# A change to a kernel

A Trainium2 kernel in raw Bass. Each change is traced through the code before it is run; then its result is given, and at the end why.

## The inputs

From the reference program:

~~~python
D_MODEL = 1024
BATCH = 1
SEQ = 256
DEPTH = 1
N_BRANCH = 4
BRANCH_W = D_MODEL // 2
DN_HEADS = 4
DN_DK = BRANCH_W // DN_HEADS
DN_DV = BRANCH_W // DN_HEADS
DN_CHUNK = 64
CONV_W = 4
GM_GROUPS = 4
GM_CH = BRANCH_W // GM_GROUPS
GM_CHUNK = 128
SW_HEADS = 8
SW_KV_HEADS = 2
SW_HD = BRANCH_W // SW_HEADS
SW_WINDOW = 128
SW_BLOCK = 128
MEM_LEN = 256
XM_HEADS = 4
XM_HD = BRANCH_W // XM_HEADS
EPS = 1e-6
NEG_INF = -1e30
IN_SPLITS = [
    3 * BRANCH_W,
    BRANCH_W,
    DN_HEADS,
    DN_HEADS,
    2 * BRANCH_W,
    BRANCH_W,
    SW_HEADS * SW_HD,
    SW_KV_HEADS * SW_HD,
    SW_KV_HEADS * SW_HD,
    BRANCH_W,
    XM_HEADS * XM_HD,
    BRANCH_W,
    N_BRANCH * D_MODEL,
]
D_IN = sum(IN_SPLITS)
DEPTH_2 = 2
N_MIXERS = 2
RMS_EPS = 1e-6
FFN_HIDDEN = 2816
Q_BLOCK = 128
NEG = -1e30
MLA_HEADS = 16
MLA_Q_LORA = 384
MLA_KV_LORA = 256
MLA_NOPE = 64
MLA_ROPE = 32
MLA_V = 64
ROPE_THETA = 10000.0
NSA_HEADS = 16
NSA_GROUPS = 4
NSA_QK = 64
NSA_V = 64
def setup_inputs(seed=0):
    out = dict(first_inputs(seed))
    for name, value in second_inputs(seed + 1).items():
        if name != "x":
            out[name + "_2"] = value
    return out
def setup_inputs(seed=0):
    import zlib
    import numpy as np
    out = dict(_drawn_inputs(seed))
    spreads = {}
    factors = {'norm_mem': 5.956,
     'sinks': 6.086,
     'ffn_norm_a_2': 8.0,
     'mix_norm_2': 8.0,
     'ffn_norm_b_2': 8.0,
     'final_norm_2': 32.648,
     'mla_q_norm_2': 8.0,
     'mla_kv_norm_2': 8.0,
     'nsa_cmp_pos_k_2': 22.44,
     'nsa_cmp_pos_v_2': 30.912,
     'rel_bias_2': 4.884}
    for name, (base, spread) in spreads.items():
        noise = np.random.default_rng([zlib.crc32(name.encode()), seed]).standard_normal(out[name].shape)
        drawn = base * np.exp(spread * noise) if base else spread * noise
        out[name] = __import__('jax').numpy.asarray(drawn.astype(out[name].dtype))
    for name, factor in factors.items():
        out[name] = (out[name] * factor).astype(out[name].dtype)
    return out
~~~

## The kernel

This version passes the check below. Parts that the changes do not touch are left out, as marked.

~~~python
import numpy as np
from contextlib import ExitStack
import concourse.bass as bass
from concourse import mybir
F32 = mybir.dt.float32
F32R = mybir.dt.float32r
ALU = mybir.AluOpType
ACT = mybir.ActivationFunctionType
AX = mybir.AxisListType
P = 128
S = 256
TT = S // P
D = 1024
KC = D // P
TW = 2048
CW = TW // KC
SLOTS = 3
EPS = 1e-6
NEG = -1e30
FFN = 2816
FT = FFN // CW
BW = 512
NBR = 4
DN_H = 4
SW_H, SW_KV, SW_D, SW_WIN = 8, 2, 64, 128
XM_H = 4
MLA_H, MLA_QL, MLA_KVL, MLA_N, MLA_R, MLA_V = 16, 384, 256, 64, 32, 64
NSA_H, NSA_G, NSA_D = 16, 4, 64
NSA_R = NSA_H // NSA_G
CMP_L, CMP_ST = 32, 16
NCMP = (S - CMP_L) // CMP_ST + 1
BUCKETS = 32
PAIRS = TT * DN_H
# ... lines 34 to 40 left out
        for half in range(2):
# ... lines 42 to 51 left out
def ffn_names(f):
    t = [f"f{f}g0", f"f{f}u0"]
    for i in range(1, FT):
        t += [f"f{f}g{i}", f"f{f}u{i}", f"f{f}d{i - 1}"]
    return t + [f"f{f}d{FT - 1}"]
PLAN = plan()
USED = {"ba": KC * P, "ng": KC * P, "uq0": 1536, "uq1": 1536, "uq2": 1536, "uq3": 1536}
TILE = {n: i for i, n in enumerate(PLAN)}
NT = len(PLAN)
PLAIN = [n for n in PLAN if n[0] not in "fu" and n[:4] != "gate" and n != "pad"]
UNIT = {n: i for i, n in enumerate(PLAIN)}
VEC = {}
# ... lines 64 to 68 left out
NVEC = _at
ROW = {}
# ... lines 71 to 74 left out
NROW = _at
LEVELS = 7
CON = {}
# ... lines 78 to 82 left out
NCON = _at
def constants():
# ... lines 85 to 87 left out
    def put(name, a):
        con[:, CON[name]:CON[name] + a.shape[1]] = a
# ... lines 90 to 97 left out
    half = MLA_R // 2
# ... lines 99 to 101 left out
    rope[64:96] = np.tile(np.cos(ang), (2, 1))
# ... lines 103 to 118 left out
def lay_out(a):
    def cols(w, c0, n=CW):
        k = w.shape[0] // P
        return w[:, c0:c0 + n].reshape(k, P, n).transpose(1, 0, 2).reshape(P, k * n)
    def narrow(w, c0, n):
        return cols(np.concatenate([w[:, c0:c0 + n], np.zeros((D, P - n), np.float32)], axis=1), 0, P)
# ... lines 125 to 138 left out
    def put(name, t):
        stream[TILE[name], :, :t.shape[1]] = t
# ... lines 141 to 170 left out
    last = np.concatenate([win_m[:, 512:640], np.zeros((D, 64), np.float32), rope, rope[:, 16:],
                           rope[:, :16]], axis=1)
# ... lines 173 to 192 left out
    for name, v in (("onorm", a["dn_norm"][0]), ("gmn", a["gm_norm"][0]), ("bs", a["spatial_b"][0].reshape(-1)),
                    ("dtb", np.tile(a["dt_bias"][0], TT)), ("alog", np.tile(a["a_log"][0], TT)),
# ... lines 195 to 213 left out
def build(nc, A, out):
    ctx = ExitStack()
    with ctx:
        def sb(name, shape, dt=F32):
            return ctx.enter_context(nc.sbuf_tensor(name, shape, dt))
        def sem(name):
            return ctx.enter_context(nc.semaphore(name))
        raw = [sb(f"raw{i}", [P, TW]) for i in range(SLOTS)]
        high = [sb(f"high{i}", [P, TW], F32R) for i in range(SLOTS)]
        low = [sb(f"low{i}", [P, TW], F32R) for i in range(SLOTS)]
        x = sb("x", [P, TT, D])
        xs = sb("xs", [P, TT, D])
        nth = sb("nth", [P, KC, S], F32R)
        ntl = sb("ntl", [P, KC, S], F32R)
        vec = sb("vec", [P, NVEC])
        row = sb("row", [P, NROW])
        con = sb("con", [P, NCON])
        small = sb("small", [P, 1000])
        SCR = 14336
        scr = sb("scr", [P, SCR])
        with nc.sbuf_tensor("yth", [P, NBR, 4, S], F32R) as yth, \
                nc.sbuf_tensor("ytl", [P, NBR, 4, S], F32R) as ytl:
            pass
        hth = sb("hth", [P, 2, S], F32R)
        htl = sb("htl", [P, 2, S], F32R)
        late = sb("late", [P, 7168])
        ps = [ctx.enter_context(nc.psum_tensor(f"ps{i}", [P, 512], F32)) for i in range(8)]
        line = nc.dram_tensor("bias_by_distance", (NSA_H, 2 * S), F32).ap()
        def carve(memory, sizes, base=0):
            got, at = {}, base
            for name, size in sizes:
                got[name] = memory[:, at:at + size]
                at += size
            assert at <= memory.shape[1], (at, sizes)
            return got
        def c_(name, w):
            return con[:, CON[name]:CON[name] + w]
        ident, upto, before, ones = (c_(n, P) for n in ("ident", "upto", "before", "ones"))
        causal, window = c_("causal", 256), c_("window", 256)
        used_small = [0]
        def tiny(w):
            used_small[0] += w
            assert used_small[0] <= 1000
            return small[:, used_small[0] - w:used_small[0]]
        def r3(ap, a):
            return ap.rearrange("p (a b) -> p a b", a=a)
        def vcol(name, c):
            return vec[:, VEC[name] + c:VEC[name] + c + 1]
        def rowof(name, w):
            return row[:, ROW[name]:ROW[name] + w]
        at_buf = carve(scr, [("s", 1024), ("p", 1024)])
        at_s = [at_buf["s"][:, 0:512], at_buf["s"][:, 512:1024], xs[:, 0, 0:512]]
        at_p = [at_buf["p"][:, 512 * i:512 * i + 512] for i in range(2)]
        xm = carve(scr, [("k", 1024), ("v", 1024), ("q", 1024), ("z", 1024), ("y", 1024)], 2048)
        sw = carve(scr, [("q", 1024), ("k", 1024), ("v", 256), ("z", 1024), ("y", 1024)], 7168)
        gm = carve(scr, [("u", 1024), ("z", 1024), ("v", 1024), ("w", 512), ("wt", 512), ("sq", 1024)], 2048)
        dn = carve(scr, [("cin", 3108), ("cact", 3072), ("tok", 3072), ("kb", 1024), ("rw", 512),
                         ("kt", 1024), ("qt", 1024), ("qgt", 512), ("kd", 512)])
        mg = carve(scr, [("sg", 2048), ("prod", 2048), ("m", 2048), ("o", 2048), ("post", 1024)])
        ff = carve(scr, [("sg", 512), ("h", 512)])
        ml = carve(scr, [("buf", 2048), ("q", 4096), ("k", 4096), ("v", 2048), ("y", 2048)])
        mlc = carve(late, [("c", 1280), ("rot", 512), ("kr", 512)])
        ns = carve(scr, [("buf", 2048), ("q", 2048), ("ks", 2048), ("vs", 512), ("vw", 512), ("xk", 1024),
                         ("xv", 1024), ("bias", 4096)])
        ns_xk_at = 2048 + 2048 + 2048 + 512 + 512
        ns["kw"] = scr[:, ns_xk_at:ns_xk_at + 2048]
        nl = carve(late, [("w1", 4096), ("y", 2048), ("vc", 1024)])
        nt_ = carve(late, [("hot", 512), ("tbl", 16), ("line", 512)], 4096)
        sems = {}
        def s_(name):
            if name not in sems:
                sems[name] = ctx.enter_context(nc.semaphore(name))
            return sems[name]
        raw_here = [s_(f"raw_here{i}") for i in range(SLOTS)]
        w_high, w_low, w_used = s_("w_high"), s_("w_low"), s_("w_used")
        bank_done = [s_("bank_done0"), s_("bank_done1")]
        def val(base, i):
            return base if i is None else i[0] * i[1] + base
        def by(i, step):
            return None if i is None else (i, step)
        def split_high(act, t, i=None):
            act.wait_ge(raw_here[t % SLOTS], val(16 * (t // SLOTS + 1), by(i, 16)))
            if t >= SLOTS:
                act.wait_ge(w_used, val(t - SLOTS + 1, by(i, SLOTS)))
            n = TW if i is not None else USED.get(PLAN[t], TW)
            nc.scalar.activation(high[t % SLOTS][:, 0:n], raw[t % SLOTS][:, 0:n], ACT.Copy).then_inc(w_high, 1)
        def split_low(dve, t, i=None):
            dve.wait_ge(w_high, val(t + 1, by(i, SLOTS)))
            n = TW if i is not None else USED.get(PLAN[t], TW)
            nc.vector.tensor_tensor(low[t % SLOTS][:, 0:n], raw[t % SLOTS][:, 0:n],
                                    high[t % SLOTS][:, 0:n].bitcast(F32), ALU.subtract).then_inc(w_low, 1)
        def plain_free(name):
            return UNIT[name] // 2
        def bank_of(name):
            return 4 + UNIT[name] % 2
        class Chain:
            def __init__(self, eng, name):
                self.eng, self.sem, self.n = eng, s_(name), 0
            def mark(self, ins):
                ins.then_inc(self.sem, 1)
                self.n += 1
            def link(self, ins):
                self.mark(ins)
                self.eng.wait_ge(self.sem, self.n)
            def join(self):
                self.eng.wait_ge(self.sem, self.n)
        as3 = lambda ap, n: ap.rearrange("p (t c) -> p t c", t=n)
        TURNS = {
# ... lines 322 to 337 left out
        def turn_banks(name):
            n = TURNS[name][1]
            return [(b, turn_at[name] + b + 1, range(2 * b, min(2 * b + 2, n))) for b in range((n + 1) // 2)]
        def pe_turn(pe, name, waits={}):
            src = TURNS[name][0]
            for b, count, chunks in turn_banks(name):
                if b in waits:
                    pe.wait_ge(*waits[b])
                for c in chunks:
                    for t in range(TT):
                        at = 256 * (c - 2 * b) + P * t
                        last = nc.tensor.transpose(ps[b][:, at:at + P], src[:, t, P * c:P * c + P], ident)
                last.then_inc(turned, 1)
# ... lines 351 to 378 left out
        def turn_done(name):
            return turn_at[name] + len(turn_banks(name))
        x_ready = s_("x_ready")
        UPDATES = ["post", "ffn0", "mla", "ffn1", "ffn2", "nsa", "ffn3"]
        NORM_OF = {"f0": "post", "mx0": "ffn0", "f1": "mla", "f2": "ffn1", "mx1": "ffn2", "f3": "nsa",
                   "final": "ffn3"}
        def updated(name, t=TT - 1):
            return TT * UPDATES.index(name) + t + 1
        NORMS = ["mem", "pre", "post", "f0", "mx0", "f1", "f2", "mx1", "f3", "final"]
# ... lines 388 to 394 left out
        norm_sum, norm_mean, norm_root, norm_scaled = (s_(n) for n in ("norm_sum", "norm_mean", "norm_root",
                                                                      "norm_scaled"))
        def act_norm(act, name):
            src = norm_src.get(name, x)
            for t in range(TT):
                if name == "mem":
                    act.wait_ge(mem_here[t], 16)
                if name == "pre":
                    act.wait_ge(x_here, 16)
                if name in NORM_OF:
                    act.wait_ge(x_ready, updated(NORM_OF[name], t))
                nc.scalar.activation(xs[:, t, :], src[:, t, :], ACT.Square,
                                     accum_out=norm_ss[name][:, t:t + 1]).then_inc(norm_sum, 1)
        def pool_norm(pool, name):
            n = NORMS.index(name)
            for t in range(TT):
                pool.wait_ge(norm_sum, TT * n + t + 1)
                nc.gpsimd.tensor_scalar(norm_ms[name][:, t:t + 1], norm_ss[name][:, t:t + 1], 1.0 / D, EPS, ALU.mult,
                                        ALU.add).then_inc(norm_mean, 1)
                pool.wait_ge(norm_mean, TT * n + t + 1)
                nc.gpsimd.tensor_tensor(norm_rs[name][:, t:t + 1], norm_ms[name][:, t:t + 1], power[:, 0:1],
                                        ALU.pow).then_inc(norm_root, 1)
        def dve_norm(dve, name, gain=None, tiles=range(TT)):
            n = NORMS.index(name)
            src = norm_src.get(name, x)
            for t in tiles:
                dve.wait_ge(norm_root, TT * n + t + 1)
                root = norm_rs[name][:, t:t + 1]
                if gain is None:
                    ins = nc.vector.tensor_scalar(xs[:, t, :], src[:, t, :], root, None, ALU.mult)
                else:
                    ins = nc.vector.scalar_tensor_tensor(out=xs[:, t, :], in0=src[:, t, :], scalar=root, in1=gain,
                                                         op0=ALU.mult, op1=ALU.mult)
                ins.then_inc(norm_scaled, 1)
        def pe_norm(pe, name):
            n = NORMS.index(name)
            for t in range(TT):
                pe.wait_ge(norm_scaled, TT * n + t + 1)
                for b, _, chunks in turn_banks(name):
                    for c in chunks:
                        at = 256 * (c - 2 * b) + P * t
                        last = nc.tensor.transpose(ps[b][:, at:at + P], xs[:, t, P * c:P * c + P], ident)
                    if t == TT - 1:
                        last.then_inc(turned, 1)
        def split_product(out_, stat, mov, first, last):
            nc.tensor.matmul(out_, stat[0], mov[0], start=first, stop=False, skip_group_check=True)
            nc.tensor.matmul(out_, stat[0], mov[1], start=False, stop=False, skip_group_check=True)
            return nc.tensor.matmul(out_, stat[1], mov[0], start=False, stop=last, skip_group_check=True)
        def slot(t, k, w):
            return [h[t % SLOTS][:, 0:k * w].rearrange("p (k w) -> p k w", k=k) for h in (high, low)]
        def weights_here(pe, t, i=None):
            pe.wait_ge(w_low, val(t + 1, by(i, SLOTS)))
        def turned_chunk(pe, name, k):
            if isinstance(name, dict):
                if k in name:
                    pe.wait_ge(*name[k])
            elif name is not None and k % 2 == 0:
                pe.wait_ge(turn_low, turn_at[name] + k // 2 + 1)
        def by_feature(out_, wt, col, act_, ks, k0=0, pe=None, after=None):
            for k in range(ks):
                turned_chunk(pe, after, k)
                last = split_product(out_, [w[:, k, col:col + P] for w in wt],
                                     [a[:, k0 + k, :] for a in act_], k == 0, k == ks - 1)
            return last
        def by_token(out_, wt, col, n, act_, ks, t, k0=0, pe=None, after=None):
            for k in range(ks):
                turned_chunk(pe, after, k)
                last = split_product(out_, [a[:, k0 + k, P * t:P * t + P] for a in act_],
                                     [w[:, k, col:col + n] for w in wt], k == 0, k == ks - 1)
            return last
        NT_ = (nth, ntl)
        def pe_plain(pe, name, kind, after=None):
            t, out_ = TILE[name], ps[bank_of(name)]
            weights_here(pe, t)
# ... lines 469 to 487 left out
            else:
                last = by_feature(out_[:, 0:S], slot(t, KC, P), 0, NT_, KC)
            last.then_inc(w_used, 1)
        def read_bank(eng, name):
            eng.wait_ge(w_used, TILE[name] + 1)
            return ps[bank_of(name)]
        def bank_read(name, ins):
            ins.then_inc(bank_done[UNIT[name] % 2], 1)
        def wait_bank(eng, name):
            eng.wait_ge(bank_done[UNIT[name] % 2], UNIT[name] // 2 + 1)
        def padded(k, g, odd):
            return k[:, S * (2 * g + odd):S * (2 * g + odd) + S]
        UNITS = []
# ... lines 501 to 525 left out
        RING = 6
        at_mx, at_nm, at_sum, at_inv, at_sinkexp = ([tiny(TT) for _ in range(RING)] for _ in range(5))
        neg_sink = tiny(SW_H)
        def cols_of(u, t):
            return slice(0, 256) if t == 1 else slice(256, 384 if u["causal"] else 512)
        def pe_units(pe, first, n):
            def scores(a):
                u = UNITS[a]
                if a >= 2:
                    pe.wait_ge(at_max if u["causal"] and UNITS[a - 2]["causal"] else at_exp, a - 1)
                for t in (1, 0):
                    c = cols_of(u, t)
                    last = nc.tensor.matmul(ps[a % 2][:, c], u["q"][:, P * t:P * t + P],
                                            u["k"][:, 0:c.stop - c.start], start=True, stop=True)
                last.then_inc(at_scored, 1)
            def turn_probs(a):
                u = UNITS[a]
                pe.wait_ge(at_exp, a + 1)
                if a >= 2:
                    pe.wait_ge(at_copied[a % 2], a // 2)
                for c in range(0, cols_of(u, 0).stop, P):
                    last = nc.tensor.transpose(ps[2 + a % 2][:, c:c + P], at_s[a % 3][:, c:c + P], ident)
                last.then_inc(at_turned, 1)
# ... lines 549 to 569 left out
        def copy_probs(eng, a):
            w = cols_of(UNITS[a], 0).stop
            eng.wait_ge(at_turned, a + 1)
            if a >= 2:
                eng.wait_ge(at_out, a - 1)
            if a % 2 == 0:
                ins = nc.scalar.activation(at_p[0][:, 0:w], ps[2][:, 0:w], ACT.Copy)
            else:
                ins = nc.scalar.activation(at_p[1][:, 0:w], ps[3][:, 0:w], ACT.Copy)
            ins.then_inc(at_copied[a % 2], 1)
        def act_units(act, first, n, sinks=False):
            for a in range(first, first + n + 2):
                if a - 2 >= first:
                    copy_probs(act, a - 2)
                if a < first + n:
# ... lines 585 to 598 left out
                    last.then_inc(at_exp, 1)
        def dve_units(dve, ch, first, n, evac, sinks=False):
            for a in range(first, first + n + 4):
                if a < first + n:
# ... lines 603 to 631 left out
        def bc(ap, n):
            return ap.unsqueeze(2).broadcast_to([ap.shape[0], ap.shape[1], n])
        def rep(ap, n):
            return ap.unsqueeze(1).broadcast_to([ap.shape[0], n, ap.shape[1]])
# ... lines 636 to 639 left out
        def act_step(act, name):
            if TILE[name] + 2 < NT:
                split_high(act, TILE[name] + 2)
        def dve_step(dve, name):
            if TILE[name] + 2 < NT:
                split_low(dve, TILE[name] + 2)
# ... lines 646 to 682 left out
        DN_TURNS = [
# ... lines 684 to 690 left out
            def evac(a, o, inv):
                h = a - first
                for t in range(TT):
                    c = slice(d * h, d * h + d)
                    if z is None:
                        last = nc.vector.tensor_scalar(y[:, t, c], o[:, d * t:d * t + d], inv[:, t:t + 1], None,
                                                       ALU.mult)
                    else:
                        last = nc.vector.scalar_tensor_tensor(out=y[:, t, c], in0=o[:, d * t:d * t + d],
                                                              scalar=inv[:, t:t + 1], in1=z[:, t, c],
                                                              op0=ALU.mult, op1=ALU.mult)
                return last
            return evac
        ff_gate, ff_h, ff_hhigh, ff_hlow, ff_tile0 = (s_("ff_" + n) for n in ("gate", "h", "hhigh", "hlow",
                                                                           "tile0"))
        def pe_ffn(pe, f):
            tb = TILE[f"f{f}g0"]
            n0 = FT * f
            def gate(t, c, i=None, after=None):
                weights_here(pe, t, i)
                if c > 0:
                    pe.wait_ge(ff_gate, val(c, by(i, 1)))
                for j in range(2):
                    last = by_feature(ps[4][:, S * j:S * j + S], slot(t, KC, CW), P * j, NT_, KC, 0, pe,
                                      None if j else after)
                last.then_inc(w_used, 1)
            def up(t, c, i=None):
                weights_here(pe, t, i)
                if c > 0:
                    pe.wait_ge(ff_h, val(c, by(i, 1)))
                for j in range(2):
                    last = by_feature(ps[5][:, S * j:S * j + S], slot(t, KC, CW), P * j, NT_, KC)
                last.then_inc(w_used, 1)
            def down(t, c, i=None, first=False, last_=False):
                weights_here(pe, t, i)
                pe.wait_ge(ff_hlow, val(c + 1, by(i, 1)))
                w = slot(t, 2, D)
                for tt in range(TT):
                    for half in range(2):
                        for j in range(2):
                            last = split_product(ps[2 * tt + half][:, :],
                                                 [h[:, j, P * tt:P * tt + P] for h in (hth, htl)],
                                                 [a[:, j, 512 * half:512 * half + 512] for a in w],
                                                 first and j == 0, last_ and j == 1)
                    if last_ and tt == 0:
                        last.then_inc(ff_tile0, 1)
                last.then_inc(w_used, 1)
            gate(tb, n0, after=f"f{f}")
            up(tb + 1, n0)
            gate(tb + 2, n0 + 1)
            up(tb + 3, n0 + 1)
            down(tb + 4, n0, first=True)
            with pe.Fori(0, FT - 2) as i:
                gate(tb + 5, n0 + 2, i)
                up(tb + 6, n0 + 2, i)
                down(tb + 7, n0 + 1, i)
            down(tb + 3 * FT - 1, n0 + FT - 1, last_=True)
        def act_ffn(act, f):
            tb = TILE[f"f{f}g0"]
            n0 = FT * f
            def gated(t, c, i=None):
                act.wait_ge(w_used, val(t + 1, by(i, SLOTS)))
                if c > 0:
                    act.wait_ge(ff_h, val(c, by(i, 1)))
                nc.scalar.activation(ff["sg"], ps[4][:, :], ACT.Silu).then_inc(ff_gate, 1)
            def rounded(t_down_before, c, i=None):
                act.wait_ge(ff_h, val(c + 1, by(i, 1)))
                if t_down_before is not None:
                    act.wait_ge(w_used, val(t_down_before + 1, by(i, SLOTS)))
                nc.scalar.activation(hth[:, :, :], r3(ff["h"], 2), ACT.Copy).then_inc(ff_hhigh, 1)
            split_high(act, tb + 2)
            gated(tb, n0)
            split_high(act, tb + 3)
            split_high(act, tb + 4)
            rounded(None, n0)
            gated(tb + 2, n0 + 1)
            split_high(act, tb + 5)
            split_high(act, tb + 6)
            rounded(tb + 4, n0 + 1)
            with act.Fori(0, FT - 2) as i:
                split_high(act, tb + 7, i)
                gated(tb + 5, n0 + 2, i)
                split_high(act, tb + 8, i)
                split_high(act, tb + 9, i)
                rounded(tb + 7, n0 + 2, i)
            if tb + 3 * FT + 1 < NT:
                split_high(act, tb + 3 * FT + 1)
        def dve_ffn(dve, f):
            tb = TILE[f"f{f}g0"]
            n0 = FT * f
            def hidden(t, c, i=None):
                dve.wait_ge(w_used, val(t + 1, by(i, SLOTS)))
                dve.wait_ge(ff_gate, val(c + 1, by(i, 1)))
                if c > 0:
                    dve.wait_ge(ff_hlow, val(c, by(i, 1)))
                nc.vector.tensor_tensor(ff["h"], ff["sg"], ps[5][:, :], ALU.mult).then_inc(ff_h, 1)
            def rest(c, i=None):
                dve.wait_ge(ff_hhigh, val(c + 1, by(i, 1)))
                nc.vector.tensor_tensor(htl[:, :, :], r3(ff["h"], 2), hth[:, :, :].bitcast(F32), ALU.subtract)\
                    .then_inc(ff_hlow, 1)
            split_low(dve, tb + 2)
            split_low(dve, tb + 3)
            hidden(tb + 1, n0)
            split_low(dve, tb + 4)
            rest(n0)
            split_low(dve, tb + 5)
            hidden(tb + 3, n0 + 1)
            split_low(dve, tb + 6)
            rest(n0 + 1)
            with dve.Fori(0, FT - 2) as i:
                split_low(dve, tb + 7, i)
                split_low(dve, tb + 8, i)
                hidden(tb + 6, n0 + 2, i)
                split_low(dve, tb + 9, i)
                rest(n0 + 2, i)
            if tb + 3 * FT + 1 < NT:
                split_low(dve, tb + 3 * FT + 1)
            for tt in range(TT):
                if tt == 0:
                    dve.wait_ge(ff_tile0, f + 1)
                else:
                    dve.wait_ge(w_used, tb + 3 * FT)
                for half in range(2):
                    xo = x[:, tt, 512 * half:512 * half + 512]
                    last = nc.vector.scalar_tensor_tensor(out=xo, in0=ps[2 * tt + half][:, :], scalar=0.5,
                                                          in1=xo, op0=ALU.mult, op1=ALU.add)
                last.then_inc(x_ready, 1)
        mg_sig, mg_mul, mg_add, mg_high, mg_low, mg_post = (
            s_("mg_" + n) for n in ("sig", "mul", "add", "high", "low", "post"))
        MB = TILE["gate000"]
        MERGED = [(0, 4, 1), (4, 6, 2), (6, 8, 3)]
        def pe_merge_gates(pe, n, half, i=None):
            for g in range(2):
                t = MB + 6 * n + 3 * half + g
                pe.wait_ge(w_low, val(t + 1, by(i, 6)))
                q = 4 * n + 2 * half + g
                if q >= 2:
                    pe.wait_ge(mg_sig, val(q - 1, by(i, 4)))
                for j in range(2):
                    last = by_feature(ps[4 + g][:, S * j:S * j + S], slot(t, KC, CW), P * j, NT_, KC)
                last.then_inc(w_used, 1)
        def pe_merge_up(pe, n, half, i=None):
            t = MB + 6 * n + 3 * half + 2
            pe.wait_ge(w_low, val(t + 1, by(i, 6)))
            u = 2 * (2 * n + half)
            if u >= 2:
                pe.wait_ge(mg_mul, val(u, by(i, 4)))
            ys = (yth[:, n, :, :], ytl[:, n, :, :]) if i is None else \
                tuple(y[:, bass.ds(i + n, 1), :, :].rearrange("p o k s -> p (o k) s") for y in (yth, ytl))
            for c in range(4):
                last = by_feature(ps[c // 2][:, S * (c % 2):S * (c % 2) + S], slot(t, 4, 512), P * c, ys, 4)
            last.then_inc(w_used, 1)
        def act_merge_branch(act, n, i=None):
            for half in range(2):
                for g in range(2):
                    t = MB + 6 * n + 3 * half + g
                    if i is not None or half + g:
                        merge_split_high(act, t + 2, i)
                    act.wait_ge(w_used, val(t + 1, by(i, 6)))
                    if n > 0:
                        act.wait_ge(mg_mul, val(4 * (n - 1) + 2 * half + g + 1, by(i, 4)))
                    nc.scalar.activation(mg["sg"][:, 1024 * half + 512 * g:1024 * half + 512 * g + 512],
                                         ps[4 + g][:, :], ACT.Sigmoid).then_inc(mg_sig, 1)
                merge_split_high(act, MB + 6 * n + 3 * half + 4, i)
        def merge_split_high(act, t, i):
            act.wait_ge(raw_here[t % SLOTS], val(16 * (t // SLOTS + 1), by(i, 32)))
            act.wait_ge(w_used, val(t - SLOTS + 1, by(i, 6)))
            nc.scalar.activation(high[t % SLOTS][:], raw[t % SLOTS][:], ACT.Copy).then_inc(w_high, 1)
        def merge_split_low(dve, t, i):
            dve.wait_ge(w_high, val(t + 1, by(i, 6)))
            nc.vector.tensor_tensor(low[t % SLOTS][:], raw[t % SLOTS][:], high[t % SLOTS][:].bitcast(F32),
                                    ALU.subtract).then_inc(w_low, 1)
        def dve_merge_branch(dve, n, i=None):
            for half in range(2):
# ... lines 865 to 868 left out
                merge_split_low(dve, t + 4, i)
                dve.wait_ge(w_used, val(t + 3, by(i, 6)))
                for b in range(2):
                    q = 4 * n + 2 * half + b
                    c = slice(1024 * half + 512 * b, 1024 * half + 512 * b + 512)
                    dve.wait_ge(mg_sig, val(q + 1, by(i, 4)))
                    if n > 0:
                        dve.wait_ge(mg_add, val(4 * (n - 1) + 2 * half + b + 1, by(i, 4)))
                    nc.vector.tensor_tensor(mg["prod"][:, c], ps[b][:, :], mg["sg"][:, c], ALU.mult)\
                        .then_inc(mg_mul, 1)
                    dve.wait_ge(mg_mul, val(q + 1, by(i, 4)))
                    if n == 0 and i is None:
                        ins = nc.vector.tensor_copy(mg["m"][:, c], mg["prod"][:, c])
# ... lines 882 to 884 left out
        (ml_ss, ml_ms, ml_rs, ml_cs, ml_q, ml_qa, ml_qd, ml_ka, ml_kd, ml_va, ml_vd, ml_krd, ml_zero) = (
            s_("ml_" + n) for n in ("ss", "ms", "rs", "cs", "q", "qa", "qd", "ka", "kd", "va",
                                    "vd", "krd", "zero"))
        def uq_here(eng, j, b):
            if b:
                eng.wait_ge(w_used, TILE[f"uq{j}"] + 1)
            else:
                eng.wait_ge(ml_q, j + 1)
        m_ss, m_ms, m_rs = tiny(4), tiny(4), tiny(4)
        mc = as3(mlc["c"], TT)
        MLC = [(t, c) for c in (slice(0, MLA_QL), slice(MLA_QL, MLA_QL + MLA_KVL)) for t in range(TT)]
# ... lines 896 to 919 left out
        BIAS_ROWS = BUCKETS + 1
        def doubled(dst, bank, c_dst):
            src = r3(bank, 2)
            d = dst.rearrange("p (c g two s) -> p g two c s", c=c_dst // 2, g=2, two=2)
            for g in range(2):
                for half in range(2):
                    yield d[64 * half:64 * half + 64, g, half], src[64 * g:64 * g + 64]
        block = ctx.enter_context(nc.Block())
        @block.sync
        def _(sp):
# ... lines 930 to 939 left out
            with sp.Fori(1, (NT - 1) // SLOTS) as i:
                for c in range(SLOTS):
                    tile = sp.snap(i * SLOTS + c)
                    sp.wait_ge(w_low, i * SLOTS + (c - SLOTS + 1))
                    sp.dma_start(raw[c][:], A["stream"][bass.ds(tile, 1)].rearrange("o p w -> (o p) w"))\
                        .then_inc(raw_here[c], 16)
            t = NT - 1
            sp.wait_ge(w_low, t - SLOTS + 1)
            sp.dma_start(raw[t % SLOTS][:], A["stream"][t]).then_inc(raw_here[t % SLOTS], 16)
            for t in range(TT):
                sp.wait_ge(norm_scaled, TT * NORMS.index("final") + t + 1)
# ... lines 951 to 953 left out
        def _(pool):
# ... lines 955 to 963 left out
            pool.wait_ge(gm_sum, TT)
            nc.gpsimd.tensor_scalar(gm_ms, gm_ss, 1.0 / BW, EPS, ALU.mult, ALU.add).then_inc(gm_mean, 1)
            pool.wait_ge(gm_mean, 1)
            nc.gpsimd.tensor_tensor(gm_rs, gm_ms, power[:, 0:TT], ALU.pow).then_inc(gm_root, 1)
            pool.wait_ge(gm_low, 1)
            nc.gpsimd.memset(cin[:, :, 0:3], 0.0).then_inc(dn_zeroed, 1)
            pool.wait_ge(dn_sum, 2)
            nc.gpsimd.tensor_scalar(d_ms, d_ss, 1.0, EPS, ALU.mult, ALU.add).then_inc(dn_mean, 1)
            pool.wait_ge(dn_mean, 1)
            nc.gpsimd.tensor_tensor(d_rs, d_ms, power, ALU.pow).then_inc(dn_root, 1)
            pool.wait_ge(dn_osum, 1)
            nc.gpsimd.tensor_scalar(d_om, d_os, 1.0 / P, EPS, ALU.mult, ALU.add).then_inc(dn_omean, 1)
            pool.wait_ge(dn_omean, 1)
            nc.gpsimd.tensor_tensor(d_or, d_om, power[:, 0:PAIRS], ALU.pow).then_inc(dn_oroot, 1)
# ... lines 978 to 981 left out
            pool.wait_ge(norm_root, TT * (NORMS.index("f0") + 1))
            nc.gpsimd.memset(scr[96:128, 2048:2048 + 2 * MLA_H * S], 0.0).then_inc(ml_zero, 1)
            pool.wait_ge(ml_zero, 1)
            pool_norm(pool, "mx0")
            for n, w in enumerate((MLA_QL, MLA_KVL)):
                c = slice(TT * n, TT * n + TT)
                pool.wait_ge(ml_ss, TT * n + TT)
                nc.gpsimd.tensor_scalar(m_ms[:, c], m_ss[:, c], 1.0 / w, EPS, ALU.mult, ALU.add).then_inc(ml_ms, 1)
                pool.wait_ge(ml_ms, n + 1)
                nc.gpsimd.tensor_tensor(m_rs[:, c], m_ms[:, c], power[:, 0:TT], ALU.pow).then_inc(ml_rs, 1)
# ... lines 992 to 1286 left out
                last = nc.vector.tensor_tensor(pair(gm["wt"], g), pair(ps[0], g), upto, ALU.mult)
# ... lines 1288 to 1387 left out
            def mask_level(l):
                for b in range(2):
                    if l >= 2:
                        dve.wait_ge(dn_p, 2 * (l - 2) + b + 1)
                    c = slice(512 * b, 512 * b + 512)
                    nc.vector.tensor_tensor(r3(d_Lms[l % 2][:, c], 4), r3(d_L[:, c], 4),
                                            rep(d_level[:, l, :], 4), ALU.mult).then_inc(dn_lm, 1)
# ... lines 1395 to 1455 left out
            def rotate(bank, n, dst):
                a = mrot[:, 0:n * S]
                ch.link(nc.vector.tensor_tensor(r3(a, n)[64:128], r3(bank, n)[64:128], rep(rope_[64:128], n),
                                                ALU.mult))
                return nc.vector.tensor_tensor(dst, r3(a, n)[64:96], r3(a, n)[96:128], ALU.add)
# ... lines 1461 to 1490 left out
            def add_to_x(names):
                for j, name in enumerate(names):
                    dve_step(dve, name)
                    xo = x[:, :, CW * j:CW * j + CW]
                    bank_read(name, nc.vector.tensor_tensor(xo, xo, r3(read_bank(dve, name), TT), ALU.add))
                wait_bank(dve, names[-2])
                wait_bank(dve, names[-1])
                nc.vector.tensor_copy(mark_col, one_col).then_inc(x_ready, TT)
# ... lines 1499 to 1521 left out
            def double_keys(name, dst):
                for o_, i_ in doubled(dst, read_bank(dve, name), NSA_G):
                    ins = nc.vector.tensor_copy(o_, i_)
                bank_read(name, ins)
# ... lines 1526 to 1581 left out
            def nsa_evac(a, o, inv):
                h, branch = (a - NSA0) % NSA_H, 1 + (a - NSA0) // NSA_H
                ch.link(nc.vector.tensor_tensor(n_ag[a % 2], inv, gate3[:, :, h, branch], ALU.mult))
                if a - NSA0 >= NSA_H:
                    dve.wait_ge(at_read, a - NSA_H + 1)
                for t in range(TT):
                    yo = ny[:, t, 64 * h:64 * h + 64]
                    last = nc.vector.scalar_tensor_tensor(out=yo, in0=o[:, 64 * t:64 * t + 64],
                                                          scalar=n_ag[a % 2][:, t:t + 1], in1=yo, op0=ALU.mult,
                                                          op1=ALU.add)
                return last
# ... lines 1593 to 1602 left out
        def _(pe):
# ... lines 1604 to 1758 left out
            for j in range(4):
# ... lines 1760 to 1763 left out
                for b in range(2):
# ... lines 1765 to 1767 left out
                    for c in range(2):
                        last = by_feature(ps[2 * (j % 2) + b][:, S * c:S * c + S], slot(t, 3, 512), P * (2 * b + c),
                                          NT_, 3, 0, pe, None if j + b + c else "mlc")
                    last.then_inc(w_used if b else ml_q, 1)
            for name in ("mlain2", "mlain0", "mlain1"):
                wait_bank(pe, name)
            t = TILE["uk"]
            weights_here(pe, t)
            for c in range(8):
                last = by_feature(ps[4 + c // 2][:, S * (c % 2):S * (c % 2) + S], slot(t, 2, D), P * c, NT_, 2, 3)
            last.then_inc(w_used, 1)
            t = TILE["uv"]
            weights_here(pe, t)
            pe.wait_ge(ml_qa, 8)
            pe.wait_ge(ml_qd, 8)
            for n in range(4):
                last = by_token(ps[n][:, :], slot(t, 2, D), 512 * (n % 2), 512, NT_, 2, n // 2, 3)
            last.then_inc(w_used, 1)
            pe.wait_ge(ml_va, 2)
            pe.wait_ge(ml_vd, 2)
# ... lines 1788 to 1796 left out
            pe_norm(pe, "f1")
            pe_ffn(pe, 1)
            def position_part(m):
                for j in range(CMP_L // 2):
                    last = nc.tensor.matmul(ps[5][:, m:m + 1], w1s[:, m, j, :], poss[:, m, j:j + 1], start=j == 0,
                                            stop=j == CMP_L // 2 - 1)
                last.then_inc(ns_posed, 1)
            pe.wait_ge(ns_tbl, 32)
            pe.wait_ge(ns_w1, 48)
            tbl = nt_["tbl"][0:BIAS_ROWS, 0:NSA_H]
            nc.tensor.matmul(ps[6][0:NSA_H, :], tbl, nt_["hot"][0:BIAS_ROWS, :], start=True, stop=True)\
                .then_inc(ns_line, 1)
            pe.wait_ge(ff_h, 2 * FT)
            position_part(0)
            pe_norm(pe, "f2")
            pe.wait_ge(ns_pos, 1)
            pe_ffn(pe, 2)
            pe.wait_ge(ff_h, 3 * FT)
            position_part(1)
            pe_norm(pe, "mx1")
            pe.wait_ge(ns_pos, 2)
            pe_plain(pe, "nkc", "F", "mx1")
            for name in ("nvc", "nq0", "ng", "nq1", "nq2", "nq3"):
                pe_plain(pe, name, "N" if name == "ng" else "F")
            wait_bank(pe, "ng")
            for t in range(TT):
# ... lines 1823 to 1843 left out
            pe.wait_ge(ns_kcd, 1)
            pe.wait_ge(ns_linec, 1)
            for name in ("nq2", "nq3"):
                wait_bank(pe, name)
# ... lines 1848 to 1883 left out
def kernel(**inputs):
    import concourse.bacc as bacc
    from concourse.bass_utils import run_bass_kernel_spmd as run
    arrays = lay_out({k: np.asarray(v) for k, v in inputs.items()})
    nc = bacc.Bacc("TRN2", target_bir_lowering=False, num_devices=1)
    A = {k: nc.dram_tensor(f"in_{k}", v.shape, F32, kind="ExternalInput").ap() for k, v in arrays.items()}
    out = nc.dram_tensor("out", (P, TT, D), F32, kind="ExternalOutput").ap()
    build(nc, A, out)
    r = run(nc, [{f"in_{k}": v for k, v in arrays.items()}], core_ids=[0])
    y = r.results[0]["out"]
    return np.ascontiguousarray(np.asarray(y).transpose(1, 0, 2)).reshape(1, S, D)
~~~

## The check

Each version is built for the chip and then run in the instruction-level simulator with its race detector on. The run must end, and the outputs must be finite and agree with the reference within bounds. A version can fail by a data race, a semaphore race, a deadlock, NaN or inf, wrong values, a read of memory that it has not written, or a refusal by the build. The simulator fills memory that was never written with NaN and refuses most reads of bytes that still belong to an earlier tile. The race detector takes semaphore waits and drains, with what follows from them, as order. Queue order serves between TensorE's matmuls and transposes, except in the row-tile case below; on another engine it does not order a compute instruction's write after an earlier compute instruction's read, whatever the distance. It also counts as data races, when nothing orders them, two engines on one PSUM bank and 32-partition quadrant, reads included; two matmuls from different row tiles of one tiling mode into one bank and quadrant; and two Pool instructions in which different Q7 cores both read or both write the same 16 partitions, the cores being counted from each operand's start partition. A wait on an engine's compute instruction covers its earlier compute instructions. Most reads of SBUF or PSUM bytes last written under another tensor's name are refused, padding included.

## Change 1, to the kernel above

~~~diff
--- before.py
+++ after.py
@@ -223,8 +223,8 @@
         low = [sb(f"low{i}", [P, TW], F32R) for i in range(SLOTS)]
         x = sb("x", [P, TT, D])
         xs = sb("xs", [P, TT, D])
-        nth = sb("nth", [P, KC, S], F32R)
-        ntl = sb("ntl", [P, KC, S], F32R)
+        nt = sb("nt", [P, 2, KC, S], F32R)
+        nth, ntl = nt[:, 0], nt[:, 1]
         vec = sb("vec", [P, NVEC])
         row = sb("row", [P, NROW])
         con = sb("con", [P, NCON])
@@ -237,7 +237,10 @@
         hth = sb("hth", [P, 2, S], F32R)
         htl = sb("htl", [P, 2, S], F32R)
         late = sb("late", [P, 7168])
-        ps = [ctx.enter_context(nc.psum_tensor(f"ps{i}", [P, 512], F32)) for i in range(8)]
+        ps = [ctx.enter_context(nc.psum_tensor(f"ps{i}", [P, 512], F32)) for i in range(4)]
+        gate_ps = ctx.enter_context(nc.psum_tensor("ps4", [P, 1024], F32))
+        up_ps = ctx.enter_context(nc.psum_tensor("ps6", [P, 1024], F32))
+        ps += [b[:, 512 * i:512 * i + 512] for b in (gate_ps, up_ps) for i in range(2)]
         line = nc.dram_tensor("bias_by_distance", (NSA_H, 2 * S), F32).ap()
         def carve(memory, sizes, base=0):
             got, at = {}, base
@@ -270,7 +273,7 @@
         dn = carve(scr, [("cin", 3108), ("cact", 3072), ("tok", 3072), ("kb", 1024), ("rw", 512),
                          ("kt", 1024), ("qt", 1024), ("qgt", 512), ("kd", 512)])
         mg = carve(scr, [("sg", 2048), ("prod", 2048), ("m", 2048), ("o", 2048), ("post", 1024)])
-        ff = carve(scr, [("sg", 512), ("h", 512)])
+        ff = carve(scr, [("sg", 512), ("h", 512), ("g", 512), ("u", 512)])
         ml = carve(scr, [("buf", 2048), ("q", 4096), ("k", 4096), ("v", 2048), ("y", 2048)])
         mlc = carve(late, [("c", 1280), ("rot", 512), ("kr", 512)])
         ns = carve(scr, [("buf", 2048), ("q", 2048), ("ks", 2048), ("vs", 512), ("vw", 512), ("xk", 1024),
@@ -455,6 +458,14 @@
                 turned_chunk(pe, after, k)
                 last = split_product(out_, [w[:, k, col:col + P] for w in wt],
                                      [a[:, k0 + k, :] for a in act_], k == 0, k == ks - 1)
+            return last
+        def by_feature_wide(bank, wt, col, pe, after):
+            for k in range(KC):
+                turned_chunk(pe, after, k)
+                nc.tensor.matmul(r3(bank, 2), wt[0][:, k, col:col + P], nt[:, :, k, :], start=k == 0, stop=False,
+                                 skip_group_check=True)
+                last = nc.tensor.matmul(bank[:, S:2 * S], wt[1][:, k, col:col + P], nth[:, k, :], start=False,
+                                        stop=k == KC - 1, skip_group_check=True)
             return last
         def by_token(out_, wt, col, n, act_, ks, t, k0=0, pe=None, after=None):
             for k in range(ks):
@@ -701,25 +712,27 @@
                                                               op0=ALU.mult, op1=ALU.mult)
                 return last
             return evac
-        ff_gate, ff_h, ff_hhigh, ff_hlow, ff_tile0 = (s_("ff_" + n) for n in ("gate", "h", "hhigh", "hlow",
-                                                                           "tile0"))
+        ff_gcross, ff_ucross, ff_gsum, ff_usum, ff_gate, ff_h, ff_hhigh, ff_hlow, ff_tile0 = (
+            s_("ff_" + n) for n in ("gcross", "ucross", "gsum", "usum", "gate", "h", "hhigh", "hlow", "tile0"))
+        def halves(banks):
+            b = banks.rearrange("p (j half s) -> p j half s", j=2, half=2)
+            return b[:, :, 0, :], b[:, :, 1, :]
         def pe_ffn(pe, f):
             tb = TILE[f"f{f}g0"]
             n0 = FT * f
             def gate(t, c, i=None, after=None):
                 weights_here(pe, t, i)
                 if c > 0:
-                    pe.wait_ge(ff_gate, val(c, by(i, 1)))
+                    pe.wait_ge(ff_gsum, val(c, by(i, 1)))
                 for j in range(2):
-                    last = by_feature(ps[4][:, S * j:S * j + S], slot(t, KC, CW), P * j, NT_, KC, 0, pe,
-                                      None if j else after)
+                    last = by_feature_wide(ps[4 + j], slot(t, KC, CW), P * j, pe, None if j else after)
                 last.then_inc(w_used, 1)
             def up(t, c, i=None):
                 weights_here(pe, t, i)
                 if c > 0:
-                    pe.wait_ge(ff_h, val(c, by(i, 1)))
+                    pe.wait_ge(ff_usum, val(c, by(i, 1)))
                 for j in range(2):
-                    last = by_feature(ps[5][:, S * j:S * j + S], slot(t, KC, CW), P * j, NT_, KC)
+                    last = by_feature_wide(ps[6 + j], slot(t, KC, CW), P * j, pe, None)
                 last.then_inc(w_used, 1)
             def down(t, c, i=None, first=False, last_=False):
                 weights_here(pe, t, i)
@@ -748,29 +761,43 @@
         def act_ffn(act, f):
             tb = TILE[f"f{f}g0"]
             n0 = FT * f
-            def gated(t, c, i=None):
+            def gate_cross(t, c, i=None):
                 act.wait_ge(w_used, val(t + 1, by(i, SLOTS)))
                 if c > 0:
                     act.wait_ge(ff_h, val(c, by(i, 1)))
-                nc.scalar.activation(ff["sg"], ps[4][:, :], ACT.Silu).then_inc(ff_gate, 1)
+                nc.scalar.activation(r3(ff["sg"], 2), halves(gate_ps)[1], ACT.Copy).then_inc(ff_gcross, 1)
+            def up_cross(t, c, i=None):
+                act.wait_ge(w_used, val(t + 1, by(i, SLOTS)))
+                if c > 0:
+                    act.wait_ge(ff_h, val(c, by(i, 1)))
+                nc.scalar.activation(r3(ff["u"], 2), halves(up_ps)[1], ACT.Copy).then_inc(ff_ucross, 1)
+            def gated(c, i=None):
+                act.wait_ge(ff_gsum, val(c + 1, by(i, 1)))
+                nc.scalar.activation(ff["sg"], ff["g"], ACT.Silu).then_inc(ff_gate, 1)
             def rounded(t_down_before, c, i=None):
                 act.wait_ge(ff_h, val(c + 1, by(i, 1)))
                 if t_down_before is not None:
                     act.wait_ge(w_used, val(t_down_before + 1, by(i, SLOTS)))
                 nc.scalar.activation(hth[:, :, :], r3(ff["h"], 2), ACT.Copy).then_inc(ff_hhigh, 1)
             split_high(act, tb + 2)
-            gated(tb, n0)
+            gate_cross(tb, n0)
+            gated(n0)
             split_high(act, tb + 3)
+            up_cross(tb + 1, n0)
             split_high(act, tb + 4)
             rounded(None, n0)
-            gated(tb + 2, n0 + 1)
+            gate_cross(tb + 2, n0 + 1)
+            gated(n0 + 1)
             split_high(act, tb + 5)
+            up_cross(tb + 3, n0 + 1)
             split_high(act, tb + 6)
             rounded(tb + 4, n0 + 1)
             with act.Fori(0, FT - 2) as i:
                 split_high(act, tb + 7, i)
-                gated(tb + 5, n0 + 2, i)
+                gate_cross(tb + 5, n0 + 2, i)
+                gated(n0 + 2, i)
                 split_high(act, tb + 8, i)
+                up_cross(tb + 6, n0 + 2, i)
                 split_high(act, tb + 9, i)
                 rounded(tb + 7, n0 + 2, i)
             if tb + 3 * FT + 1 < NT:
@@ -778,29 +805,39 @@
         def dve_ffn(dve, f):
             tb = TILE[f"f{f}g0"]
             n0 = FT * f
-            def hidden(t, c, i=None):
-                dve.wait_ge(w_used, val(t + 1, by(i, SLOTS)))
+            def gate_sum(c, i=None):
+                dve.wait_ge(ff_gcross, val(c + 1, by(i, 1)))
+                if c > 0:
+                    dve.wait_ge(ff_gate, val(c, by(i, 1)))
+                nc.vector.tensor_tensor(r3(ff["g"], 2), halves(gate_ps)[0], r3(ff["sg"], 2), ALU.add).then_inc(ff_gsum, 1)
+            def hidden(c, i=None):
+                dve.wait_ge(ff_ucross, val(c + 1, by(i, 1)))
+                nc.vector.tensor_tensor(r3(ff["u"], 2), halves(up_ps)[0], r3(ff["u"], 2), ALU.add).then_inc(ff_usum, 1)
                 dve.wait_ge(ff_gate, val(c + 1, by(i, 1)))
+                dve.wait_ge(ff_usum, val(c + 1, by(i, 1)))
                 if c > 0:
                     dve.wait_ge(ff_hlow, val(c, by(i, 1)))
-                nc.vector.tensor_tensor(ff["h"], ff["sg"], ps[5][:, :], ALU.mult).then_inc(ff_h, 1)
+                nc.vector.tensor_tensor(ff["h"], ff["sg"], ff["u"], ALU.mult).then_inc(ff_h, 1)
             def rest(c, i=None):
                 dve.wait_ge(ff_hhigh, val(c + 1, by(i, 1)))
                 nc.vector.tensor_tensor(htl[:, :, :], r3(ff["h"], 2), hth[:, :, :].bitcast(F32), ALU.subtract)\
                     .then_inc(ff_hlow, 1)
             split_low(dve, tb + 2)
+            gate_sum(n0)
             split_low(dve, tb + 3)
-            hidden(tb + 1, n0)
+            hidden(n0)
             split_low(dve, tb + 4)
             rest(n0)
+            gate_sum(n0 + 1)
             split_low(dve, tb + 5)
-            hidden(tb + 3, n0 + 1)
+            hidden(n0 + 1)
             split_low(dve, tb + 6)
             rest(n0 + 1)
             with dve.Fori(0, FT - 2) as i:
                 split_low(dve, tb + 7, i)
+                gate_sum(n0 + 2, i)
                 split_low(dve, tb + 8, i)
-                hidden(tb + 6, n0 + 2, i)
+                hidden(n0 + 2, i)
                 split_low(dve, tb + 9, i)
                 rest(n0 + 2, i)
             if tb + 3 * FT + 1 < NT:
@@ -1803,13 +1840,14 @@
                 last.then_inc(ns_posed, 1)
             pe.wait_ge(ns_tbl, 32)
             pe.wait_ge(ns_w1, 48)
+            pe.wait_ge(ff_h, 2 * FT)
             tbl = nt_["tbl"][0:BIAS_ROWS, 0:NSA_H]
             nc.tensor.matmul(ps[6][0:NSA_H, :], tbl, nt_["hot"][0:BIAS_ROWS, :], start=True, stop=True)\
                 .then_inc(ns_line, 1)
-            pe.wait_ge(ff_h, 2 * FT)
             position_part(0)
             pe_norm(pe, "f2")
             pe.wait_ge(ns_pos, 1)
+            pe.wait_ge(ns_linec, 1)
             pe_ffn(pe, 2)
             pe.wait_ge(ff_h, 3 * FT)
             position_part(1)
~~~

### Trace

1. Hunks in order.
 - `nth`, `ntl` become views of one `nt` [P, 2, KC, S] F32R.
 - `ps` keeps four one-bank tensors. Banks 4-5 become `gate_ps`, banks 6-7 `up_ps`, and slices of them fill `ps[4..7]`.
 - `ff` gains `g` (scr 1024:1536) and `u` (scr 1536:2048).
 - `by_feature_wide` is new: two matmuls per k.
 - Four semaphores are new: gcross, ucross, gsum, usum. `halves` is new.
 - PE `gate` uses ps[4], ps[5] and waits on `ff_gsum`; `up` uses ps[6], ps[7] and waits on `ff_usum`.
 - ACT gets `gate_cross`, `up_cross` and a changed `gated`. DVE gets `gate_sum` and a changed `hidden`.
 - PE's wait on `ff_h` 2*FT moves before the `ns_line` matmul, and a wait on `ns_linec` is put before `pe_ffn(pe, 2)`.

2. Space and shapes. `nt` holds 2·8·256·4 = 16384 bytes per partition, as much as the two old tensors together, so SBUF does not grow. PSUM is 4·2 KiB + 2·4 KiB = 16 KiB, all eight banks. Each slice `b[:, 512 * i:512 * i + 512]` is exactly one bank. `.rearrange` is called on `gate_ps` itself; `add_to_x` already does that on a PSUM tensor from `read_bank`.

3. Is the wide matmul legal and arithmetically right? `r3(bank, 2)` is [P, 2, 256], and `nt[:, :, k, :]` is [P, 2, 256]: 512 moving columns, one bank of output. The Trainium skill's PSUM page gives one matmul at most one bank, 512 fp32, so it fits. At k=0, `start` clears the bank's bits and writes both halves: high·high in columns 0:256, high·low in 256:512. The second matmul, start False, adds low·high to 256:512, where the bits are now set. For k=1..7 everything accumulates. The sum of the halves is the old three-product value. The left half never sees stop=True; that page says `last_mm` has no observable effect, and `skip_group_check=True` is given.

4. Are both parts of `nt` ready? `turned_chunk(pe, after, k)` waits on `turn_low` for chunk pair k//2 before the first matmul reads the low part. For j=1 and for `up` the waits have already been passed on the same queue. The writers go through `nth`/`ntl`, which are now views of `nt`, so the tensor name matches.

5. Gate path at c=0 (f=0). PE `gate(tb)` raises w_used to tb+1. ACT waits for it, copies columns 256:512 of banks 4 and 5 into sg, and raises gcross to 1. DVE waits for gcross 1, reads columns 0:256 of both banks plus sg, writes g, and raises gsum to 1. ACT waits for gsum 1, reads g and overwrites sg, whose reader has finished. The two bank readers therefore never overlap, and PE `gate` for c=1 waits for gsum 1, which follows both. DVE has one PSUM input, which is legal. The ACT read spans two banks, which the advanced-details page allows on trn2.

6. Up path. ACT `up_cross` waits for w_used past the up tile, writes u and raises ucross. DVE waits for it, adds in place over an identical pattern, raises usum, then waits for usum and gate c+1 before h = sg·u. The next `up` waits for usum. ACT meanwhile reads banks 6-7 at most while DVE reads 4-5.

7. Reuse of g, u, sg at c=1, at a middle trip c=10 and at c=21. `gate_cross(c)` and `up_cross(c)` wait for ff_h >= c, so `hidden(c-1)` has read sg and u. `gate_sum(c)` waits for ff_gate >= c, so `gated(c-1)` has read g. h keeps its hlow wait, and hlow follows hhigh, so ACT's read of h is covered too. In the loop, val(n0+2+1, (i, 1)) reaches n0+22 on i=19, equal to FT increments; f=1 goes on from 22 with n0=22.

8. Could the new alternation deadlock? Prologue: `split_high(tb+2)`, gate_cross, then ACT blocks on gsum. DVE passes `split_low(tb+2)` and reaches gate_sum: no block. `split_low(tb+3)` needs w_high tb+4, which ACT issues right after `gated`. `up_cross(tb+1)` needs PE `up`, whose weights were split earlier. `hidden` then `rounded` then `rest` then `gate_sum(n0+1)`: ACT goes from rounded to gate_cross, and PE `gate(tb+2)` has w_low tb+3 and gsum n0+1. Loop trip i=0: `gate(tb+5)` needs w_low tb+6, from `split_low(tb+5)` in the prologue, and gsum n0+2, already there. `up(tb+6)` needs w_low tb+7 from `split_low(tb+6)`. `down(tb+7)` needs w_low tb+8, made at the trip's head, and hlow n0+2. ACT's `rounded(tb+7)` comes after that. The last trip has the same shape. No cycle.

9. Do g and u clobber anything live? They end at scr 2048. The Pool memset during ffn0 starts at `scr[96:128, 2048:...]`, just beyond. Columns 1024:2048 held mg's sg or `at_p` before. Their users precede the x update on their engines, and both new writers follow it through x_ready, norm and w_used.

10. First use of banks 6-7 by `up`. The `uk` chunks fill ps[4..7], read by ACT and DVE before the MLA update. PE waits for norm_scaled of f1, which follows DVE's earlier instructions and, through norm_sum and Pool's norm_root, ACT's. f0, f2 and f3 have the same chain.

11. `ns_line` writes ps[6]. ff_h 2*FT implies usum of the last chunk, so both readers are done. `position_part(0)` into ps[5] is covered by the same count, since ff_h implies gate, which implies gsum. Before ffn2, ns_pos 1 protects bank 5 and the added ns_linec 1 protects bank 6. Is the producer of ns_linec issued before its own engine's ffn2? That line is left out. A copy placed after ffn2 would make a hang. No printed line shows that placement; the matmul it reads is issued between ffn1 and ffn2. `position_part(1)` waits for ff_h 3*FT, which again covers bank 5.

12. Semaphore count rises by four; the total cannot be formed from the printed lines.

13. Weighing: no printed fault. The riskiest new access is DVE's read of banks 4-5 beside ACT's read of the same banks, closed by `dve.wait_ge(ff_gcross, val(c + 1, by(i, 1)))`. The residual risk is the unseen place of the ns_linec copy. The forecast is a pass.

Verdict before the run: it passes the check (chance of passing: 83 in 100).

### Result

The version passed the check. It also gave the right result on a Trainium2 chip.

## Why change 1 passed

A near version failed with a data race:

~~~text
RaceCondition: Single-core race (core 0)
WRITE(scr) without proper synchronization with prior op WRITE(scr) which is Pool instruction #35, but this WRITE is only synchronized with Pool instructions through #34.
Prior Instruction I-162 :  PL Memset wait:S[norm_root]>=8 out=[dt.float32@scr_set+1378304:[[14336, 32], [1, 8192]]] mode=Const constant=0  update:S[ml_zero]++1
Current Instruction I-753 : ACT Activation wait:S[w_used]>=57 out=[dt.float32@scr_set+2048:[[14336, 128], [1, 512]]] in=[dt.float32@ps4_set+256:[[1024, 128], [512, 2], [1, 256]], 0, 1, 0] func=ActivationFunctionType.Copy  update:S[ff_gcross]++1
~~~

From that version to this one (the hunks that bear on the fault; one other is left out):

~~~diff
--- before.py
+++ after.py
@@ -274,5 +274,5 @@
                          ("kt", 1024), ("qt", 1024), ("qgt", 512), ("kd", 512)])
         mg = carve(scr, [("sg", 2048), ("prod", 2048), ("m", 2048), ("o", 2048), ("post", 1024)])
-        ff = carve(scr, [("sg", 512), ("h", 512), ("g", 512), ("u", 512), ("gx", 512), ("ux", 512)])
+        ff = carve(scr, [("sg", 512), ("h", 512), ("g", 512), ("u", 512)])
         ml = carve(scr, [("buf", 2048), ("q", 4096), ("k", 4096), ("v", 2048), ("y", 2048)])
         mlc = carve(late, [("c", 1280), ("rot", 512), ("kr", 512)])
@@ -765,15 +765,13 @@
                 act.wait_ge(w_used, val(t + 1, by(i, SLOTS)))
                 if c > 0:
-                    act.wait_ge(ff_gsum, val(c, by(i, 1)))
-                nc.scalar.activation(r3(ff["gx"], 2), halves(gate_ps)[1], ACT.Copy).then_inc(ff_gcross, 1)
+                    act.wait_ge(ff_h, val(c, by(i, 1)))
+                nc.scalar.activation(r3(ff["sg"], 2), halves(gate_ps)[1], ACT.Copy).then_inc(ff_gcross, 1)
             def up_cross(t, c, i=None):
                 act.wait_ge(w_used, val(t + 1, by(i, SLOTS)))
                 if c > 0:
-                    act.wait_ge(ff_usum, val(c, by(i, 1)))
-                nc.scalar.activation(r3(ff["ux"], 2), halves(up_ps)[1], ACT.Copy).then_inc(ff_ucross, 1)
+                    act.wait_ge(ff_h, val(c, by(i, 1)))
+                nc.scalar.activation(r3(ff["u"], 2), halves(up_ps)[1], ACT.Copy).then_inc(ff_ucross, 1)
             def gated(c, i=None):
                 act.wait_ge(ff_gsum, val(c + 1, by(i, 1)))
-                if c > 0:
-                    act.wait_ge(ff_h, val(c, by(i, 1)))
                 nc.scalar.activation(ff["sg"], ff["g"], ACT.Silu).then_inc(ff_gate, 1)
             def rounded(t_down_before, c, i=None):
~~~

The change adds two scratch columns blocks, and the tight place is where they end. `ff = carve(scr, [("sg", 512), ("h", 512), ("g", 512), ("u", 512)])` stops at column 2048. Pool's `nc.gpsimd.memset(scr[96:128, 2048:2048 + 2 * MLA_H * S], 0.0)` starts exactly there. It waits only for `norm_root` 8, which is f0's norm, so it may run during the first FFN.

The near version carved `gx` at 2048:2560 and `ux` at 2560:3072. The message names the pair: the memset at offset 1378304 = 96·14336 + 2048, and the ACT Copy to offset 2048 that raises `ff_gcross`. Nothing orders that write after the memset; the overlap is partitions 96 to 127. The deciding rule, a write over a write without synchronization, comes from the message.

This version puts the gate's cross half in `sg` and the up half in `u`. That reuse is kept right by `act.wait_ge(ff_h, val(c, by(i, 1)))`: the previous `hidden` has read both before either is overwritten. In `sg`, `act.wait_ge(ff_gsum, val(c + 1, by(i, 1)))` holds the Silu until DVE has read the cross half.

The trace in hindsight. Step 9 decided it: it set the end 2048 against the memset's start, the near version's fault. Steps 5 and 7 close the reuse of `sg`, `g` and `u`.

Step 7 has false counts: "reaches n0+22 on i=19", "c=21" and "with n0=22". CW = 2048/8 = 256, so FT = 2816/256 = 11; the last trip is i=8, reaching n0+11, c=10 is the last chunk of f=0, and f=1 has n0=11. Its equality with FT still holds.

Step 6 errs in "while DVE reads 4-5": `gated` waits for `ff_gsum` before `up_cross`, so that read has ended.

Steps 10 and 11 rested partly on left-out lines. The pass settles the `ns_linec` doubt, and step 12's semaphore total, for build and simulator; the chip run was right too.

To carry over. When a change carves new buffers out of shared scratch, compare their end column with every early memset or prefetch that another engine makes there for a later phase, and check what that write waits for. If space is saved by reusing a buffer, find the wait that covers its last reader.
